# A change to a kernel

A Trainium2 kernel in Tile. Each change is traced through the code before it is run; then its result is given, and at the end why.

## The inputs

From the reference program:

~~~python
D_MODEL = 1024
BATCH = 1
SEQ = 1024
DEPTH = 1
DEC_BATCH = 8
DEC_SEQ = 4
PAST_LEN = 2048
PAGE_SIZE = 128
DN_HEADS = 4
DN_DK = 128
DN_DV = 128
CONV_W = 4
DN_CHUNK = 64
DN_QK = DN_HEADS * DN_DK
DN_V = DN_HEADS * DN_DV
CONV_DIM = 2 * DN_QK + DN_V
SW_GROUPS = ((128, 1), (512, 4), (2048, 16))
SW_HEADS = 4
SW_DH = 64
SW_W = SW_HEADS * SW_DH
SW_BLOCK = 128
IN_SIZES = (DN_QK, DN_QK, DN_V, DN_HEADS, DN_HEADS, DN_V) + (SW_W,) * (3 * len(SW_GROUPS))
IN_DIM = sum(IN_SIZES)
MIX_OUT = DN_V + SW_W
MEM_LEN = 256
MEM_HEADS = 4
MEM_DH = D_MODEL // MEM_HEADS
PEER_HEADS = 8
PEER_NKEYS = 128
PEER_N = PEER_NKEYS * PEER_NKEYS
PEER_DQ = 256
PEER_DHALF = PEER_DQ // 2
PEER_TOPK = 16
PEER_BLOCK = 128
NORM_EPS = 1e-6
kernel_name = 'hymba_deltanet_dilated_peer_step'
F32 = jnp.float32
~~~

The reference program's inputs, by name, type and shape:

~~~text
x_prompt: float32 [1, 1024, 1024]
x_sample: float32 [8, 4, 1024]
state_delta: float32 [1, 8, 4, 128, 128]
state_conv: float32 [1, 8, 3, 1536]
cache_win1: float32 [1, 8, 128, 2, 4, 64]
cache_win2: float32 [1, 8, 512, 2, 4, 64]
cache_win3: float32 [1, 8, 2048, 2, 4, 64]
cache_mem_kv: float32 [1, 8, 256, 2, 4, 256]
mem_prompt: float32 [1, 256, 1024]
g_mix: float32 [1, 1024]
w_in: float32 [1, 1024, 4360]
conv_w: float32 [1, 4, 1536]
a_log: float32 [1, 4]
dt_bias: float32 [1, 4]
g_onorm: float32 [1, 128]
w_out: float32 [1, 768, 1024]
g_memq: float32 [1, 1024]
g_memkv: float32 [1, 1024]
w_mq: float32 [1, 1024, 1024]
w_mkv: float32 [1, 1024, 2048]
w_mo: float32 [1, 1024, 1024]
g_ffn: float32 [1, 1024]
w_pq: float32 [1, 1024, 2048]
sub_keys: float32 [1, 8, 2, 128, 128]
expert_u: float32 [1, 16384, 1024]
expert_v: float32 [1, 16384, 1024]
g_final: float32 [1024]
~~~

## The kernel

This version passes the check below. Parts that the changes do not touch are left out, as marked.

~~~python
from contextlib import ExitStack
from itertools import chain
import numpy as np
import concourse.bacc as bacc
import concourse.bass as bass
import concourse.tile as tile
from concourse import bass_utils, mybir
from concourse._compat import with_exitstack
F32 = mybir.dt.float32
F32R = mybir.dt.float32r
BF16 = mybir.dt.bfloat16
I32 = mybir.dt.int32
U32 = mybir.dt.uint32
AF = mybir.ActivationFunctionType
ALU = mybir.AluOpType
AX = mybir.AxisListType
PSUM = bass.MemoryType.PSUM
DRAM = bass.MemoryType.DRAM
P = 128
D = 1024
KD = 8
NE = 16384
UT = 32
GI = 4
STEPS = (1, 5)
PACE = (1, 2, 2, 2, 2, 2, 2, 2, 2)
RATES = (3100, 3100, 2300, 2300)
EARLY = 28
NDT = 8
NTM = 5
SEQ = 1024
NS = 32
NB = 8
TD = 4
GROUPS = ((0, 256), (256, 512), (768, 256))
SG = 0
DG = 1
ND = GROUPS[DG][1]
COPIES = 4
WB = 3
NTK = 6
GAT = 4
EPS = 1e-6
DH = 64
NEG = -1.0e30
DILS = (1, 4, 16)
WBS = (128, 512, 2048)
LEVELS = (1, 2, 4, 8, 16, 32, 64)
CF_PARTS = (("ident", 128), ("tri", 128), ("mean", 1), ("triS", 32),
            ("sameS", 32), ("ones", 1), ("eps", 2), ("indb", 8))
CB_PARTS = (("bm", 256), ("iota16", 16), ("iota", 128), ("wm", 896), ("wmS", 480), ("lvl", 896), ("capT", 128), ("capN", 128), ("capTS", 32), ("capNS", 32), ("hh", 128))
def _offsets(parts):
    out, o = {}, 0
    for n, w in parts:
        out[n] = (o, w)
        o += w
    return out, o
CF_OFF, CF_N = _offsets(CF_PARTS)
CB_OFF, CB_N = _offsets(CB_PARTS)
def const_arrays():
    f = np.zeros((P, CF_N), np.float32)
    b = np.zeros((P, CB_N), np.float32)
    def cf(n):
        o, w = CF_OFF[n]
        return f[:, o:o + w]
    def cb(n):
        o, w = CB_OFF[n]
        return b[:, o:o + w]
    i = np.arange(P)
    cf("ident")[:] = np.eye(P)
    cf("tri")[:] = i[:, None] <= i[None, :]
    cb("capT")[:] = np.where(i[:, None] <= i[None, :], 0.0, NEG)
# ... lines 73 to 108 left out
class Kern:
    def __init__(self, ctx, tc, I, O):
        self.tc, self.nc, self.I, self.O = tc, tc.nc, I, O
        self.const = ctx.enter_context(tc.tile_pool(name="const", bufs=1))
        self.sb = ctx.enter_context(tc.tile_pool(name="sb", bufs=1))
        self.ps = ctx.enter_context(tc.tile_pool(name="ps", bufs=1, space=PSUM))
        self.dr = ctx.enter_context(tc.tile_pool(name="dr", bufs=1, space=DRAM))
# ... lines 116 to 119 left out
        self.gate = iter(())
        self.busy, self.calls = False, 0
        self.zq = []
    def mm(self, out, lhsT, rhs, **kw):
        x = self.nc.tensor.matmul(out, lhsT, rhs, **kw)
        n = int(np.prod(out.shape[1:]))
        self.work += max(n, 64) * (4 if rhs.dtype == F32 else 1)
        if self.work > self.rate:
            self.work -= self.rate
            traced = self.nc.cur_bb.bb.instructions
            x = next((traced[i] for i in range(len(traced) - 1, -1, -1) if traced[i].engine == mybir.EngineType.DVE))
            self.anchors.append(x)
    def paced(self, steps):
        it = iter(self.anchors)
        while True:
            x = next(it, None)
            with self.tc.issue_after(x) if x is not None else ExitStack():
                if next(steps, self) is self:
                    return
    def t(self, shape, tag, bufs, dt=F32):
        self.uid += 1
        return self.sb.tile(list(shape), dt, tag=tag, name=f"{tag}_{self.uid}", bufs=bufs)
    def p(self, shape, tag="ps", dt=F32):
        self.uid += 1
        bufs = {"ps": 2, "tp": 2, "po": 1, "dl": 3}[tag]
        return self.ps.tile(list(shape), dt, tag=tag, name=f"{tag}_{self.uid}", bufs=bufs)
    def tmp(self, shape=(P, 4, P), dt=F32):
        if int(np.prod(shape[1:])) <= P:
            return self.t(shape, "tms", 4, dt)
        return self.t(shape, "tmp", NTM, dt)
    def dtmp(self, shape=(P, 4, P), dt=F32):
        return self.t(shape, "dtm", NDT, dt)
    def small(self, shape, dt=F32):
        return self.t(shape, "small", 6, dt)
    def dsm(self, shape, dt=F32):
        return self.t(shape, "dsm", 11, dt)
    def sel(self, shape, dt=F32):
        return self.t(shape, "sel", 8, dt)
    def setup(self):
        nc, I = self.nc, self.I
        self.x0 = self.t((P, KD, GROUPS[0][1] + NS), "O", 1)
        self.load_x(0, self.x0)
        cf = self.const.tile([P, CF_N], F32, name="cf")
        nc.sync.dma_start(cf, I["cf"])
        self.C = {n: cf[:, o:o + w] for n, (o, w) in CF_OFF.items()}
        cb = self.const.tile([P, CB_N], BF16, name="cb")
        nc.gpsimd.dma_start(cb, I["cb"])
        self.CB = {n: cb[:, o:o + w] for n, (o, w) in CB_OFF.items()}
        identb = self.const.tile([P, P], BF16, name="identb")
        nc.vector.tensor_copy(identb, self.C["ident"])
        self.identb = identb
        gains = self.const.tile([P, 5, KD], F32, name="gains")
        nc.sync.dma_start(gains, I["gains"])
        self.gains = gains
        gon = self.const.tile([P, P], F32, name="gon")
        nc.sync.dma_start(gon, I["g_onorm"].to_broadcast([P, P]))
        self.gon = gon
        al = self.const.tile([P, 2, 4], F32, name="al")
        nc.sync.dma_start(al[:, 0], I["a_log"].to_broadcast([P, 4]))
        nc.sync.dma_start(al[:, 1], I["dt_bias"].to_broadcast([P, 4]))
        na = self.const.tile([P, 4], F32, name="na")
        nc.scalar.activation(na, al[:, 0], AF.Exp)
        nc.vector.tensor_scalar(na, na, -1.0, None, op0=ALU.mult)
        self.nega, self.dtb = na, al[:, 1]
        cw = self.const.tile([P, 12, 4], F32, name="cw")
        nc.sync.dma_start(cw, I["conv_w"])
        self.cw = cw
        hist = self.const.tile([P, 12, 3], F32, name="hist")
        nc.vector.memset(hist, 0.0)
        self.hist = hist
        S = self.const.tile([P, 4, P], F32, name="Sst")
        nc.vector.memset(S, 0.0)
        self.S = S
        self.hk = self.dr.tile([P, 2, P], F32, name="hk")
        self.hv = self.dr.tile([P, 256], F32, name="hv")
        self.kscr = [None] + [self.dr.tile([P, 2, SEQ], F32, name=f"kscr{g}") for g in (1, 2)]
        self.vscr = [None] + [self.dr.tile([2, P, 4, 256], F32, name=f"vscr{g}") for g in (1, 2)]
        self.hscr = self.dr.tile([SEQ + NS, D], F32, name="hscr")
        self.fscr = self.dr.tile([SEQ + NS, D], F32, name="fscr")
        self.gscr = self.dr.tile([ND // UT, P, P * UT], F32, name="gscr")
        self.tscr = self.dr.tile([2, P, KD, ND], F32, name="tscr")
        self.uscr = self.dr.tile([EARLY, P, ND], F32, name="uscr")
        self.mscr = self.dr.tile([2, P, 2048], F32, name="mscr")
# ... lines 203 to 228 left out
    def operand(self, a, n, kn=KD, tags=(("fr", 1, 3), ("acc", 1, 3), ("oh", 1, 2))):
        if self.gi:
            return ([a[:, k] for k in range(kn)],)
        hi, lo, k = [], self.t((P, kn, n), "A", 1, F32R), 0
        for tag, bufs, m in tags:
            m = min(m, kn - k)
            if m:
                x = self.t((P, m, n), tag, bufs, F32R)
                self.split(a[:, k:k + m, :n], x, lo[:, k:k + m, :n])
                hi += [x[:, j] for j in range(m)]
                k += m
        return hi, [lo[:, k] for k in range(kn)]
    @staticmethod
    def products(x, y):
        pairs = [(x[0], y[0])] if len(x) == 1 else [(x[0], y[0]), (x[0], y[1]), (x[1], y[0])]
        return [(u[k], v[k]) for u, v in pairs for k in range(len(u))]
    def contract(self, q, terms):
        for j, (x, y) in enumerate(terms):
            self.mm(q, x, y, start=j == 0, stop=j == len(terms) - 1)
    def sprinkle(self, k):
        if self.busy:
            return
        self.busy = True
        self.calls += 1
        for _ in range(k if k > 100 else STEPS[self.calls > 9]):
            next(self.gate, None)
        self.busy = False
    def norm_T(self, src, g, n, dst):
        nc, C = self.nc, self.C
        nb = -(-n // P)
# ... lines 259 to 280 left out
    def proj_T(self, w, a, n, m=P):
        q = self.p((P, n))
        self.contract(q[:m], [(x[:, :m], y[:, :n]) for x, y in self.products(w, a)])
        return q[:m]
    def mem_kv(self, a):
        nc, I, O = self.nc, self.I, self.O
        nc.sync.dma_start(a, I["memT"].rearrange("(k p) m -> p k m", p=P))
        self.norm_T(a, 2, 256, a)
        yield
        for i in range(4):
            for j in (i, 4 + i):
                ws = []
                for kh in range(2):
                    w = self.t((P, 4, 256), "zz", 2)
                    nc.sync.dma_start(w, I["w_mkv"][j][:, 4 * kh:4 * kh + 4])
                    ws.append(w)
                dst = self.tmp((P, 2, 256))
                for c in range(2):
                    cs = slice(c * P, (c + 1) * P)
                    q = self.p((P, 256))
                    for k in range(KD):
                        w = ws[k // 4][:, k % 4]
                        if j < 4:
                            self.mm(q, w[:, cs], a[:, k, :256], start=k == 0, stop=k == KD - 1)
                        else:
                            self.mm(q, a[:, k, cs], w, start=k == 0, stop=k == KD - 1)
                    nc.scalar.activation(dst[:, c], q, AF.Copy)
                if j < 4:
                    nc.sync.dma_start(O["p_memk"][:, 2 * i:2 * i + 2], dst)
                else:
                    nc.sync.dma_start(O["p_memv"].rearrange("(m p) c -> p m c", p=P)[:, :, i * 256:(i + 1) * 256], dst)
                nc.sync.dma_start(self.mscr[j // 4, :, i * 512:(i + 1) * 512], dst.rearrange("p a b -> p (a b)"))
            yield
    def load_x(self, gi, h):
        nc, I = self.nc, self.I
        t0, L = GROUPS[gi]
        nc.sync.dma_start(h[:, :, :L], I["xpT"].rearrange("(k p) t -> p k t", p=P)[:, :, t0:t0 + L])
        if gi == SG:
            nc.sync.dma_start(h[:, :, L:L + NS], I["xsT"].rearrange("(k p) t -> p k t", p=P))
    def gates(self, gi, L, n, a):
        nc, I = self.nc, self.I
        gb = self.t((P, 4, 2, 4), "gb", 1)
        w = self.t((P, KD, 8), "wab", 1)
        nc.sync.dma_start(w, I["w_ab"])
        ab = self.tmp((8, n))
        raw = [([x[:, k] for k in range(KD)],) for x in (w, a)]
        nc.scalar.activation(ab, self.proj_T(raw[0], raw[1], n, m=8), AF.Copy)
        nb = L // P
        q = self.p((P, 4, 8))
        x = self.small((P, 4, 8))
        if gi == SG:
            nc.vector.memset(x, 0.0)
        for b in range(nb):
            nc.tensor.transpose(q[:, b], ab[:, b * P:(b + 1) * P], self.C["ident"][:8, :8])
        nc.vector.tensor_copy(x[:, :nb], q[:, :nb])
        if gi == SG:
            nc.tensor.transpose(q[:NS, nb], ab[:, L:], self.C["ident"][:8, :8])
            nc.vector.tensor_copy(x[:NS, nb], q[:NS, nb])
            nb += 1
        x = x[:, :nb]
        nc.scalar.activation(gb[:, :nb, 1], x[:, :, 4:8], AF.Sigmoid)
        y = self.small((P, 4, 4))
        y = y[:, :nb]
        nc.vector.tensor_tensor(y, x[:, :, 0:4], self.dtb[:, None, :].to_broadcast([P, nb, 4]), op=ALU.add)
        e = self.small((P, 4, 4))
        e = e[:, :nb]
        nc.vector.tensor_scalar(e, y, -1.0, None, op0=ALU.mult)
        nc.vector.tensor_tensor(e, e, y, op=ALU.max)
        nc.scalar.activation(e, e, AF.Exp, scale=-1.0)
        nc.scalar.activation(e, e, AF.Ln, bias=1.0)
        nc.vector.scalar_tensor_tensor(e, y, 0.0, e, op0=ALU.max, op1=ALU.add)
        nc.vector.tensor_tensor(gb[:, :nb, 0], e, self.nega[:, None, :].to_broadcast([P, nb, 4]), op=ALU.mult)
        return gb
    def conv(self, gi, L, n, ch, q, y, stc, ncv):
        nc, cw = self.nc, self.cw
        pc = self.tmp((P, 3 + L + (56 if stc is not None else 0)))
        nc.gpsimd.tensor_copy(pc[:, 0:3], self.hist[:, ch])
        nc.scalar.activation(pc[:, 3:3 + L], q[:, :L], AF.Copy)
        nc.gpsimd.tensor_copy(self.hist[:, ch], pc[:, L:L + 3])
        acc = self.tmp((P, n))
        views = [(acc[:, :L], lambda j: pc[:, j:j + L])]
        if gi == SG:
            ps = pc[:, 3 + L:3 + L + 56].rearrange("p (b j) -> p b j", b=NB)
            nc.scalar.activation(ps[:, :, 3:7], q[:, L:].rearrange("p (b j) -> p b j", b=NB), AF.Copy)
            nc.gpsimd.tensor_copy(ps[:, :, 0:3], stc[:, ch])
            nc.gpsimd.tensor_copy(ncv[:, ch], ps[:, :, 4:7])
            views.append((acc[:, L:].rearrange("p (b j) -> p b j", b=NB), lambda j: ps[:, :, j:j + TD]))
        for av, xv in views:
            nc.scalar.activation(av, xv(0), AF.Copy, scale=cw[:, ch, 0:1])
            for j in range(1, 4):
                nc.vector.scalar_tensor_tensor(av, xv(j), cw[:, ch, j:j + 1], av, op0=ALU.mult, op1=ALU.add)
        nc.scalar.activation(y, acc, AF.Silu)
    def delta_in(self, gi, L, n, h, a, stc, ncv, qk_all, vz_all, vzs, ssp):
        nc, C = self.nc, self.C
        nb = L // P
        smp = gi == SG
        w, w2 = self.wtile("w_in", 2 * h), self.wtile("w_in", 2 * h + 1)
        qk = qk_all[:, :, h, :n]
        vz = vz_all[:, :, h]
        for c in range(2):
            self.conv(gi, L, n, 4 * c + h, self.proj_T(w[c], a, n), qk[:, c], stc, ncv)
        if gi == 0:
            zT = self.tmp((P, n))
            nc.scalar.activation(zT, self.proj_T(w2[1], a, n), AF.Copy)
        vT = self.tmp((P, n))
        self.conv(gi, L, n, 8 + h, self.proj_T(w2[0], a, n), vT, stc, ncv)
        zp = self.p((P, 4, P))
        if gi == 0:
            for b in range(nb + smp):
                m = P if b < nb else NS
                nc.tensor.transpose(zp[:m, b], zT[:, b * P:b * P + m], C["ident"])
        for b in range(nb if gi else 0):
            self.contract(zp[:, b], [(x[:, b * P:(b + 1) * P], y) for x, y in self.products(a, w2[1])])
        zt = self.tmp((P, 4, P))
        nc.scalar.activation(zt[:, :nb], zp[:, :nb], AF.Silu)
        nc.vector.tensor_tensor(vz[:, :nb, P:], zt[:, :nb], self.gon[:, None, :].to_broadcast([P, nb, P]), op=ALU.mult)
        if smp:
            nc.scalar.activation(zt[:NS, nb], zp[:NS, nb], AF.Silu)
            nc.vector.tensor_tensor(vzs[:NS, 1, h], zt[:NS, nb], self.gon[:NS], op=ALU.mult)
        vp = self.p((P, 4, P), "dl")
        for b in range(nb + smp):
            m = P if b < nb else NS
            nc.tensor.transpose(vp[:m, b], vT[:, b * P:b * P + m], C["ident"])
        nc.scalar.activation(vz[:, :nb, :P], vp[:, :nb], AF.Copy)
        if smp:
            nc.scalar.activation(vzs[:NS, 0, h], vp[:NS, nb], AF.Copy)
        for c in range(2):
            sq = self.tmp((P, n))
            nc.scalar.activation(sq, qk[:, c], AF.Square)
            for b in range(nb):
                self.mm(ssp[:, c, h, b:b + 1], sq[:, b * P:(b + 1) * P], C["ones"], start=True, stop=True)
            if smp:
                self.mm(ssp[:NS, c, h, nb:nb + 1], sq[:, L:], C["ones"], start=True, stop=True)
    def delta_l2(self, gi, L, n, qk, ssp):
        nc, C = self.nc, self.C
        nb = L // P
        smp = gi == SG
        ss = self.small((P, 2, 4, 4))
        for c, sc, bi in ((0, 128.0, 1), (1, 1.0, 0)):
            nc.scalar.activation(ss[:, c, :, :nb], ssp[:, c, :, :nb], AF.Sqrt, scale=sc, bias=C["eps"][:, bi:bi + 1])
            if smp:
                nc.scalar.activation(ss[:NS, c, :, nb], ssp[:NS, c, :, nb], AF.Sqrt, scale=sc, bias=C["eps"][:NS, bi:bi + 1])
        nc.vector.reciprocal(ss[:, :, :, :nb], ss[:, :, :, :nb])
        if smp:
            nc.vector.reciprocal(ss[:NS, :, :, nb], ss[:NS, :, :, nb])
        for h in range(4):
            for c in (1, 0):
                rb = self.p((P, n))
                for b in range(nb):
                    self.mm(rb[:, b * P:(b + 1) * P], ss[:, c, h, b:b + 1].to_broadcast([P, P]), C["ident"], start=True, stop=True)
                if smp:
                    self.mm(rb[:, L:], ss[:NS, c, h, nb:nb + 1].to_broadcast([NS, P]), C["ident"][:NS, :NS], start=True, stop=True)
                nc.vector.tensor_tensor(qk[:, c, h, :n], qk[:, c, h, :n], rb, op=ALU.mult)
    def delta_core(self, m, kT, qT, g, beta, tri, capT, capN, nlev):
        nc, C = self.nc, self.C
        nb = 4
# ... lines 437 to 457 left out
        G = self.p((P, nb, m), "dl")
        for h in range(nb):
            self.mm(G[:m, h, :], kT[:, h, :], kT[:, h, :], start=True, stop=True)
        L = gN
        for h in range(nb):
            nc.vector.scalar_tensor_tensor(L[:m, h, :], G[:m, h, :], beta[:, h:h + 1], gN[:m, h, :], op0=ALU.mult, op1=ALU.mult)
        A = self.p((P, nb, m), "dl")
# ... lines 465 to 468 left out
        def level(l):
            x = self.dtmp((P, nb, m))
            nc.vector.tensor_tensor(x[:m], L[:m], self.CB["lvl"][:m, None, l * P:l * P + m].to_broadcast([m, nb, m]), op=ALU.mult)
            return x
        def half(x, l, up):
            w = LEVELS[l]
            return x.rearrange("p h (s u j) -> p h s u j", u=2, j=w)[:, :, :, up]
        ident = C["ident"][:m, :m]
# ... lines 477 to 485 left out
        for l in range(1, nlev):
# ... lines 487 to 491 left out
            Y = self.p((P, nb, m), "dl")
# ... lines 493 to 513 left out
    def keys_decayed(self, m, kT, ek):
        nc = self.nc
        kp = self.p((P, 4, P), "dl")
        kd = self.dtmp((P, 4, P))
        for h in range(4):
            nc.tensor.transpose(kp[:m, h, :], kT[:, h, :], self.C["ident"])
        for h in range(4):
            nc.scalar.activation(kd[:m, h], kp[:m, h], AF.Copy, scale=ek[:m, h:h + 1])
        return kd
    def out_norm(self, m, o, zg, dst):
        nc, C = self.nc, self.C
# ... lines 525 to 534 left out
            nc.tensor.transpose(tp[:, h], on[:m, h], C["ident"][:m, :m])
        nc.scalar.activation(dst, tp, AF.Copy)
    def delta_block(self, b, qk, vz, gb, oT):
        nc, C, S = self.nc, self.C, self.S
# ... lines 539 to 542 left out
        dl = self.dsm((P, 4))
# ... lines 544 to 569 left out
        self.out_norm(P, os, vz[:, b, :, P:], oT[:, 0:4, bs])
    def delta_sample(self, L, qk, vzs, gb, oT):
        nc, C, I, O = self.nc, self.C, self.I, self.O
        m = NS
# ... lines 574 to 581 left out
        gi = self.dsm((P, 4, NB))
# ... lines 583 to 585 left out
        dl = self.dsm((P, 4, NB))
# ... lines 587 to 622 left out
        smp = gi == SG
# ... lines 624 to 657 left out
        nb, lq = (L // P, P) if g == 0 else (4, L // 4)
# ... lines 659 to 694 left out
    def win_outputs_p(self, g, kt, vt):
        nc, O = self.nc, self.O
        L = GROUPS[2][1]
# ... lines 698 to 713 left out
    def tokview(ap, g):
        if g == 0:
            return ap
        if g == 1:
            return ap.rearrange("p (i r) -> p r i", r=4)
        return ap.rearrange("p (i s c) -> p s i c", s=4, c=4)
    @staticmethod
    def blkview(ap, g):
        if g == 0:
            return ap
        if g == 1:
            return ap.rearrange("p (r i) -> p r i", r=4)
        return ap.rearrange("p (s i c) -> p s i c", s=4, c=4)
    @staticmethod
    def win_blocks(g, gi, nb):
        if g == 0:
            bs = [[0]] if gi == 0 else []
            o = len(bs)
            return bs + [list(range(b, min(b + 2, nb))) for b in range(o, nb, 2)]
        return [[0, 1], [2, 3]]
    def win_prompt(self, g, gi, L, wq, kt, vt, oT, run):
        nc, C = self.nc, self.C
# ... lines 736 to 738 left out
        nb, lq = (L // P, P) if g == 0 else (4, L // 4)
# ... lines 740 to 780 left out
                            nc.tensor.transpose(tp[:r, c, :], e[:lq, j, o:o + r], C["ident"][:lq, :lq])
# ... lines 782 to 793 left out
        nc, C = self.nc, self.C
# ... lines 795 to 800 left out
            nc.tensor.transpose(q[:, b, :], ml[:lq, b], C["ident"][:lq, :lq])
# ... lines 802 to 805 left out
            nc.tensor.transpose(q[:, b], rows[:, b * P:(b + 1) * P], C["ident"][:8, :8])
# ... lines 807 to 834 left out
    def diag(self, pr, t8, srcs):
        nc = self.nc
        z = self.tmp((P, 8, 64))
        nc.gpsimd.memset(z, 0.0)
        zf = z.rearrange("p t c -> p (t c)")
        for rows, hh, src in srcs:
            o = hh * NS + 8 * t8
            nc.vector.tensor_copy(zf[rows, o:o + 65 * 7 + 1:65], src[:, 8 * t8:8 * t8 + 8])
        return z
    def diag_b(self, srcs):
        nc = self.nc
        z = self.tmp((P, NB, 64))
        nc.gpsimd.memset(z, 0.0)
        for rows, hh, src in srcs:
            for b in range(NB):
                nc.vector.tensor_copy(z[rows, b, hh * NS + b * TD:hh * NS + (b + 1) * TD], src[:, b * TD:(b + 1) * TD])
        return z
# ... lines 852 to 881 left out
        nc, C, I = self.nc, self.C, self.I
# ... lines 883 to 885 left out
        nc.scalar.activation(e, s, AF.Exp, bias=nm[:, :1], accum_out=l[:, :1])
        tp = self.p((P, 2, P))
        pn = self.tmp((P, 2, P))
        nc.tensor.transpose(tp[:, 0, :], e[:, :P], C["ident"])
        nc.tensor.transpose(tp[:NS, 1, :], e[:, P:], C["ident"])
# ... lines 891 to 905 left out
        O, M, d = run
# ... lines 907 to 920 left out
        nc.scalar.activation(O, O, AF.Copy, scale=w[:, 0:1])
        nc.vector.scalar_tensor_tensor(O, op, w[:, 1:2], O, op0=ALU.mult, op1=ALU.add)
    def ztile(self):
        return self.zq.pop(0) if self.zq else self.t((P, 8, P), "zz", 2)
    def win_sample_out(self, L, run, oT):
        nc, C = self.nc, self.C
        O, _, d = run
        nc.vector.reciprocal(d, d)
        om = self.tmp((P, P))
        nc.vector.scalar_tensor_tensor(om, O, d, self.CB["hh"], op0=ALU.mult, op1=ALU.mult)
        tp = self.p((P, P))
        nc.tensor.transpose(tp, om, C["ident"])
        o2 = self.tmp((P, P))
        nc.scalar.activation(o2, tp, AF.Copy)
        for pr in range(2):
            nc.vector.tensor_tensor(oT[:, 4 + pr, L:], o2[:, pr * DH:pr * DH + NS], o2[:, pr * DH + NS:(pr + 1) * DH], op=ALU.add)
    def win_outputs_s(self, g, ks, vs):
        nc, C, O = self.nc, self.C, self.O
        tp = self.p((P, 2, P))
        kr = self.tmp((P, 2, P))
        for c in range(2):
            nc.tensor.transpose(tp[:NS, c, :], ks[:, c, :], C["ident"])
        nc.scalar.activation(kr[:NS], tp[:NS], AF.Copy)
        w = WBS[g]
        out = O[f"s_win{g}"]
        for b in range(NB):
            nc.sync.dma_start(out[b, w - TD:, 0, :], kr[b * TD:(b + 1) * TD].rearrange("p a b -> p (a b)"))
            nc.sync.dma_start(out[b, w - TD:, 1, :], vs[b * TD:(b + 1) * TD])
    def win_copies(self):
        for g in range(3):
            w = WBS[g]
            step = 256
            for b in range(NB):
                for r in range(0, w - TD, step):
                    e = min(r + step, w - TD)
                    yield self.O[f"s_win{g}"][b, r:e], self.I[f"cache_win{g}"][b, r + TD:e + TD]
    def copy_after(self, ins, count=COPIES):
        for _ in range(count):
            c = next(self.copies, None)
            if c is not None:
                with self.tc.issue_after(ins):
                    self.nc.sync.dma_start(*c)
    def add_proj(self, name, kn, src, n, h):
        nc = self.nc
        for i in range(4):
            ws = self.wtile(name, i, kn)
            for c in range(2):
                d = h[:, 2 * i + c, :n]
                nc.vector.tensor_tensor(d, d, self.proj_T(ws[c], src, n), op=ALU.add)
    def mem_attn(self, gi, L, n, a, h, mq):
        nc, C, I = self.nc, self.C, self.I
        nb = L // P
# ... lines 973 to 996 left out
                        nc.tensor.transpose(tp[:, m, j, :], e[:, j, m, :], C["ident"])
# ... lines 998 to 1004 left out
    def softmax_rows(self, s, e):
        nc = self.nc
        nn = s.shape[1]
        mx = self.small((P, nn))
        nc.vector.tensor_reduce(mx, s, axis=AX.X, op=ALU.max, negate=True)
        l = self.small((P, nn))
        for j in range(nn):
            nc.scalar.activation(e[:, j], s[:, j], AF.Exp, bias=mx[:, j:j + 1], accum_out=l[:, j:j + 1])
        nc.vector.reciprocal(l, l)
        for j in range(nn):
            nc.scalar.activation(e[:, j], e[:, j], AF.Copy, scale=l[:, j:j + 1])
    def mem_sample(self, L, mq):
        nc, C, I = self.nc, self.C, self.I
        bm = self.CB["bm"].rearrange("p (b t) -> p b t", b=NB)
        qz = []
        for hd in range(4):
            z = self.dtmp((P, 2, NB, NS))
            for c in range(2):
                nc.vector.tensor_tensor(z[:, c], mq[:, 2 * hd + c, None, L:L + NS].to_broadcast([P, NB, NS]), bm, op=ALU.mult)
            qz.append(z)
        s = self.p((P, 256), "po")
        for b in range(NB):
            ks = self.halves_load(I["cmk"][b].rearrange("p (x k) m -> p x k m", x=2), b)
            for hd in range(4):
                for c in range(2):
                    self.mm(s[hd * NS:(hd + 1) * NS], qz[hd][:, c, b], ks[hd // 2][:, 2 * (hd % 2) + c, :],
                                     start=b == 0 and c == 0, stop=b == NB - 1 and c == 1, skip_group_check=True)
        e = self.dtmp((P, 2, P))
        self.softmax_rows(s[:, None, :], e.rearrange("p a b -> p (a b)")[:, None, :])
        tp = self.p((P, 2, P), "dl")
        for m in range(2):
            nc.tensor.transpose(tp[:, m, :], e[:, m, :], C["ident"])
        pz = []
        for hd in range(4):
            z = self.dtmp((P, 2, NB, NS))
            for m in range(2):
                nc.vector.tensor_tensor(z[:, m], tp[:, m, None, hd * NS:(hd + 1) * NS].to_broadcast([P, NB, NS]), bm, op=ALU.mult)
            pz.append(z)
        o = self.p((P, 256), "po")
        for b in range(NB):
            vs = self.halves_load(I["cmv"][b], b)
            for hd in range(4):
                for m in range(2):
                    self.mm(o[hd * NS:(hd + 1) * NS], pz[hd][:, m, b], vs[m][:, hd], start=b == 0 and m == 0,
                                     stop=b == NB - 1 and m == 1, skip_group_check=True)
        os = self.dtmp((P, 2, P))
        nc.scalar.activation(os.rearrange("p a b -> p (a b)"), o, AF.Copy)
        tp2 = self.p((P, 2, P), "dl")
        for c in range(2):
            nc.tensor.transpose(tp2[:, c, :], os[:, c, :], C["ident"])
        for hd in range(4):
            nc.scalar.activation(mq[:, 2 * hd:2 * hd + 2, L:L + NS], tp2[:, :, hd * NS:(hd + 1) * NS], AF.Copy)
    def halves_load(self, src, b):
        r = []
        for x in range(2):
            j = (2 * b + x) % 8
            if j == 0:
                self.mem4 = self.t((P, 4, 4, 256), "A", 1)
            y = self.mem4[:, j] if j < 4 else self.t((P, 4, 256), ("wk", "wv")[j % 2], 2)
            self.nc.sync.dma_start(y, src[:, x])
            r.append(y)
        return r
    def top16(self, jobs):
        nc = self.nc
        for src, vals, idx, _ in jobs:
            nc.vector.max(out=vals[:, 0:8], in_=src)
        for src, vals, idx, _ in jobs:
            nc.vector.max_index(idx[:, 0:8], vals[:, 0:8], src)
        for src, vals, idx, w in jobs:
            nc.vector.match_replace(out=w, in_to_replace=vals[:, 0:8], in_values=src, imm_value=-3.0e38)
        for src, vals, idx, w in jobs:
            nc.vector.max(out=vals[:, 8:16], in_=w)
        for src, vals, idx, w in jobs:
            nc.vector.max_index(idx[:, 8:16], vals[:, 8:16], w)
    def peer_route(self, gi, L, n, f, hres):
        nc, C = self.nc, self.C
        nb = L // P
        blocks = [(P, b * P) for b in range(nb)] + ([(NS, L)] if gi == SG else [])
        nt = len(blocks)
        f = self.operand(f, n, tags=(("wk", 2, 3), ("wk", 2, 3), ("wv", 2, 2)))
        self.spare = "dtm", NDT, 512
        eid, gate = self.t((P, 8, nt, 16), "eid", 2, I32), self.t((P, nt, 8, 16), "gate", 2)
        for h in range(8):
            yield
            w = self.wtile("w_pq", h)
            sk = self.t((P, 2, P), "sk", 1)
# ... lines 1091 to 1093 left out
            for c in range(2):
                qt = self.tmp((P, n))
                nc.scalar.activation(qt, self.proj_T(w[c], f, n), AF.Copy)
                s = self.p((P, 4, P))
                st = self.tmp((P, 4, P))
                for b, (m, c0) in enumerate(blocks):
                    self.mm(s[:m, b, :], qt[:, c0:c0 + m], sk[:, c, :], start=True, stop=True)
                nc.scalar.activation(st[:, :nb], s[:, :nb], AF.Copy)
                if gi == SG:
                    nc.scalar.activation(st[:NS, nb], s[:NS, nb], AF.Copy)
# ... lines 1104 to 1111 left out
        for b, (m, c0) in enumerate(blocks):
            self.softmax_gate(m, gate[:, b])
        self.picks[gi] = [(eid[:, :, b], gate[:, b].rearrange("p h k -> p (h k)")) for b in range(nt)]
    def select(self, m, sv, si, eid, cv):
        nc, C = self.nc, self.C
        nb = sv.shape[1]
# ... lines 1118 to 1146 left out
        nc.vector.tensor_tensor(i12.rearrange("p n t k -> p (n t) k"), ohv[..., 0], ohv[..., 1], op=ALU.add)
        nc.vector.scalar_tensor_tensor(eid, i12[:, :, 0], 128.0, i12[:, :, 1], op0=ALU.mult, op1=ALU.add)
    def softmax_gate(self, m, cv):
        nc = self.nc
        mx = self.sel((P, 8))
        nc.vector.tensor_copy(mx[:m], cv[:m, :, 0])
        nc.vector.tensor_tensor(cv[:m], cv[:m], mx[:m, :, None].to_broadcast([m, 8, 16]), op=ALU.subtract)
        nc.scalar.activation(cv[:m], cv[:m], AF.Exp)
        sm = self.sel((P, 8))
        nc.vector.tensor_reduce(sm[:m], cv[:m], axis=AX.X, op=ALU.add)
        nc.vector.reciprocal(sm[:m], sm[:m])
        nc.vector.tensor_tensor(cv[:m], cv[:m], sm[:m, :, None].to_broadcast([m, 8, 16]), op=ALU.mult)
    def row(self):
        return self.t((P, D), "gat", GAT)
    def gather(self, src, idx, dst):
        return self.nc.gpsimd.indirect_dma_start(out=dst, out_offset=None, in_=src,
                                          in_offset=bass.IndirectOffsetOnAxis(ap=idx, axis=0))
    def experts(self, fr, eid, gate, acc):
        nc, I = self.nc, self.I
        hid = self.t((P, P), "hid", 1)[:, :gate.shape[1]]
        for s in range(gate.shape[1]):
            u = self.row()
            self.gather(I["expert_u"], eid[:, s // 16, s % 16:s % 16 + 1], u)
            nc.vector.tensor_tensor_reduce(out=u, in0=u, in1=fr, scale=1.0, scalar=0.0, op0=ALU.mult, op1=ALU.add,
                                           accum_out=hid[:, s:s + 1])
            yield
        nc.scalar.activation(hid, hid, AF.Gelu_apprx_tanh)
        nc.vector.tensor_tensor(hid, hid, gate, op=ALU.mult)
        yield from self.experts_v(eid, hid, acc)
    def split(self, x, hi, lo):
        nc = self.nc
        nc.scalar.activation(hi, x, AF.Copy)
        nc.vector.tensor_tensor(lo, x, hi.bitcast(F32), op=ALU.subtract)
    def gate_dense(self, route):
        nc, C = self.nc, self.C
        yield from route
        i1g, i2 = self.t((P, 2, ND), "vzs", 1), self.t((P, ND), "cv", 1)
        for b, (eid, gate) in enumerate(self.picks[DG]):
            c0, m = b * P, P
            x = self.dtmp((P, 2, P), I32)
            xf = self.dtmp((P, 2, P))
            for c, (op, v) in enumerate(((ALU.logical_shift_right, 7), (ALU.bitwise_and, 127))):
                nc.vector.tensor_scalar(x[:m, c].rearrange("p (h k) -> p h k", k=16), eid[:m], v, None, op0=op)
            nc.scalar.activation(xf[:m], x[:m], AF.Copy)
            q = self.p((P, 3, m), "dl")
            for c, y in enumerate((xf[:m, 0], gate[:m], xf[:m, 1])):
                nc.tensor.transpose(q[:, c], y, C["ident"][:m, :m])
            nc.scalar.activation(i1g[:, :, c0:c0 + m], q[:, :2], AF.Copy)
            nc.scalar.activation(i2[:, c0:c0 + m], q[:, 2], AF.Copy)
            yield
        for sub in range(ND // UT):
            st = self.t((P, P, UT), "C", 1)
            for t4 in range(0, UT, 4):
                r = min(4, UT - t4)
                o1, o2 = self.dtmp(), self.dtmp()
                for j in range(r):
                    t = sub * UT + t4 + j
                    i1, g = (i1g[:, c, t:t + 1] for c in range(2))
                    nc.scalar.activation(o2[:, j], self.CB["iota"], AF.Abs, bias=i2[:, t:t + 1], scale=-1.0)
                    nc.vector.tensor_scalar(o1[:, j], self.CB["iota"], i1, g, op0=ALU.is_equal, op1=ALU.mult)
                nc.scalar.activation(o2[:, :r], o2[:, :r], AF.Relu, scale=-1.0, bias=1.0)
                q = self.p((P, 4, P), "dl")
                for j in range(r):
                    self.mm(q[:, j], o2[:, j], o1[:, j], start=True, stop=True)
                nc.scalar.activation(st[:, :, t4:t4 + r].rearrange("p u t -> p t u"), q[:, :r], AF.Copy)
                yield
            nc.sync.dma_start(self.gscr[sub], st.rearrange("p u t -> p (u t)"))
    def expert_up(self, e, fh, fl):
        nc = self.nc
        u = self.t((P, KD, P), "wv", 2)
        nc.sync.dma_start(u, self.I["expert_uT"][e])
        uh, ul = self.t((P, KD, P), "wk", 2, F32R), self.t((P, KD, P), "zz", 2, F32R)
        self.split(u, uh, ul)
        q = self.p((P, ND))
        ops = [(x[:, k], y[:, k]) for x, y in ((uh, fh), (uh, fl), (ul, fh)) for k in range(KD)]
        for j, (x, y) in enumerate(ops):
            self.mm(q, x, y, start=j == 0, stop=j == len(ops) - 1)
        x = self.tmp((P, ND))
        nc.scalar.activation(x, q, AF.Gelu_apprx_tanh)
        return x
    def dense(self, route):
        nc, I = self.nc, self.I
        fl, fh = self.t((P, KD, ND), "B", 1, F32R), self.t((P, KD, ND), "C", 1, F32R)
        last = self.t((P, ND), "vzs", 1)
        for k in range(KD):
            x = self.tmp((P, ND))
            nc.sync.dma_start(x, self.tscr[0, :, k])
            self.split(x, fh[:, k], fl[:, k])
        self.rate = RATES[2]
        side = route
        early = {e: i for i, e in enumerate(e for e in range(P) if e * EARLY // P != (e + 1) * EARLY // P)}
        for e, i in early.items():
            for _ in range(PACE[i // 4] if i % 4 == 0 and i // 4 < len(PACE) else 0):
# ... lines 1240 to 1243 left out
        self.rate = RATES[3]
        accs = [self.p((P, ND), tag) for tag in ("tp", "tp", "dl", "dl", "dl", "po", "ps")]
        def gelu(e):
            if e not in early:
                return self.expert_up(e, fh, fl)
            x = self.tmp((P, ND))
            nc.sync.dma_start(x, self.uscr[early[e]])
            return x
# ... lines 1252 to 1284 left out
        return h
    def experts_v(self, eid, c, acc):
        nc = self.nc
        for s in range(c.shape[1]):
            v = self.row()
            self.gather(self.I["expert_v"], eid[:, s // 16, s % 16:s % 16 + 1], v)
            nc.vector.scalar_tensor_tensor(acc, v, c[:, s:s + 1], acc, op0=ALU.mult, op1=ALU.add)
            yield
    def finish(self, acc, out):
        nc = self.nc
        m = acc.shape[0]
        gf = self.t((P, D), "gat", GAT)[:m]
        nc.gpsimd.dma_start(gf, self.I["g_final"].to_broadcast([m, D]))
        junk = self.t((P, D), "gat", GAT)[:m]
        ss = self.t((P, 1), "fs", 2)[:m]
        nc.scalar.activation(junk, acc, AF.Square, accum_out=ss)
        nc.scalar.activation(ss, ss, AF.Sqrt, scale=1.0 / D, bias=self.C["eps"][:m, :1])
        nc.vector.reciprocal(ss, ss)
        nc.vector.scalar_tensor_tensor(acc, acc, ss, gf, op0=ALU.mult, op1=ALU.mult)
        nc.gpsimd.dma_start(out, acc)
    def finish_T(self, h):
        t0, L = GROUPS[DG]
        self.norm_T(h, 4, ND, h)
        for b in range(L // P):
            self.rows(h, b * P, P, self.O["y_p"], t0 + b * P)
    def store_rows(self, src, gi, scr):
        t0, L = GROUPS[gi]
        for b in range(L // P):
            self.rows(src, b * P, P, scr, t0 + b * P)
        if gi == SG:
            self.rows(src, L, NS, scr, SEQ)
    def rows(self, src, c0, m, scr, r0):
        nc = self.nc
        for q4 in range(2):
            q = self.p((P, 4, P))
            for k in range(4):
                nc.tensor.transpose(q[:m, k, :], src[:, 4 * q4 + k, c0:c0 + m], self.C["ident"])
            st = self.tmp()
            nc.scalar.activation(st[:m], q[:m], AF.Copy)
            nc.sync.dma_start(scr[r0:r0 + m, q4 * 512:(q4 + 1) * 512], st[:m].rearrange("p a b -> p (a b)"))
    def base(self, gi):
        nc, I, O, C = self.nc, self.I, self.O, self.C
        self.gi = gi
        self.spare = "gat", GAT, 1024
        smp = gi == SG
        t0, L = GROUPS[gi]
        nb = L // P
        n = L + (NS if smp else 0)
        if gi == 2:
            ah = self.t((P, 2, KD, n), "A", 1)
        a = self.x0 if gi == 0 else self.t((P, KD, n), "C", 1) if gi == 1 else ah[:, 0]
        if gi:
            self.load_x(gi, a)
        self.norm_T(a, 0, n, a)
        stc = ncv = None
        if smp:
            stc, ncv = (x for x in [self.t((P, 2, 12, NB, 3), "cv", 1)] for x in (x[:, 0], x[:, 1]))
            srun = self.t((P, P), "so", 1), self.t((P, 2), "sm", 1), self.t((P, 1), "sd", 1)
            nc.sync.dma_start(stc, I["state_conv"])
        gb = self.gates(gi, L, n, a)
        a = self.operand(a, n)
        run = []
        o, b = self.t((P, 6 * n + 1024 * smp), "O", 1), self.t((P, 4096 if gi == 2 else 8 * n + 1024 * smp), "B", 1)
        oT = o[:, :6 * n].rearrange("p (k t) -> p k t", k=6)
        qk = b[:, :8 * n].rearrange("p (c h t) -> p c h t", c=2, h=4)
        c = self.t((P, 4096), "A" if gi == 1 else "C", 1) if gi < 2 else b[:, 2048:]
        vz = c[:, :nb * 1024].rearrange("p (b h x) -> p b h x", b=nb, h=4)
        vzs = self.t((P, 2, 4, P), "vzs", 1) if smp else None
        self.zq = [x[:, w * n:].rearrange("p (b t) -> p b t", b=8) for x, w in ((o, 6), (b, 8))] if smp else []
        mem = self.mem_kv(c[:, 2048:].rearrange("p (k m) -> p k m", k=KD)) if gi == 0 else iter(())
        def windows(i):
            wq, kt, vt, ks, vs = self.win_proj(i, gi, L, n, a)
            self.win_prompt(i, gi, L, wq, kt, vt, oT, run)
            if smp:
                self.win_sample(i, self.s_scores(i, L, wq, ks), vs, srun)
        next(mem, None)
        ssp = self.p((P, 2, 4, 4), "dl")
        for h in range(4):
            self.delta_in(gi, L, n, h, a, stc, ncv, qk, vz, vzs, ssp)
        self.delta_l2(gi, L, n, qk, ssp)
        next(mem, None)
        for i in range(3):
            for j in (((0,), (1,), ()), ((0, 1), (2,), (3,)))[nb > 2][i]:
                self.delta_block(j, qk, vz, gb, oT)
            if i == 1 and smp:
                self.delta_sample(L, qk, vzs, gb, oT)
            windows(i)
            next(mem, None)
        if gi == 2:
            nc.sync.dma_start(O["p_convT"], self.hist)
            nc.sync.dma_start(O["p_delta"].rearrange("h k v -> k h v"), self.S)
        if smp:
            nc.sync.dma_start(O["s_convT"], ncv)
            self.win_sample_out(L, srun, oT)
# ... lines 1379 to 1397 left out
        return self.peer_route(gi, L, n, f, h)
    def peer(self, gi, sel):
        nc, O = self.nc, self.O
        t0, L = GROUPS[gi]
        for b in range(L // P):
            r0 = t0 + b * P
            fr = self.t((P, D), "fr", 1)
            nc.gpsimd.dma_start(fr, self.fscr[r0:r0 + P])
            acc = self.t((P, D), "acc", 1)
            nc.gpsimd.dma_start(acc, self.hscr[r0:r0 + P])
            yield from self.experts(fr, *sel[b], acc)
            self.finish(acc, O["y_p"][r0:r0 + P])
    def peer_samples(self, eid, gate):
        nc = self.nc
        m, r0 = NS, SEQ
        parts = P // m
        slots = P // parts
        e4, g4 = self.t((P, slots), "e4", 1, I32), self.t((P, slots), "g4", 1)
        fr, acc = self.t((P, D), "fr", 1), self.t((P, D), "acc", 1)
        nc.gpsimd.memset(acc, 0.0)
        nc.gpsimd.dma_start(acc[:m], self.hscr[r0:r0 + m])
        for j in range(parts):
            rows = slice(j * m, (j + 1) * m)
            heads = slice(j * 8 // parts, (j + 1) * 8 // parts)
            nc.vector.tensor_copy(e4[rows].rearrange("p (h k) -> p h k", k=16), eid[:m, heads])
            nc.vector.tensor_copy(g4[rows], gate[:m, j * slots:(j + 1) * slots])
            nc.gpsimd.dma_start(fr[rows], self.fscr[r0:r0 + m])
        e4 = e4.rearrange("p (h k) -> p h k", k=16)
        yield from self.experts(fr, e4, g4, acc)
        for j in range(1, parts):
            part = self.row()[:m]
            nc.scalar.activation(part, acc[j * m:(j + 1) * m], AF.Copy)
            nc.vector.tensor_tensor(acc[:m], acc[:m], part, op=ALU.add)
        self.finish(acc[:m], self.O["y_s"])
    def run(self):
        self.setup()
        self.copies = self.win_copies()
        self.picks = {}
        for gi in range(3):
            route = self.base(gi)
            if gi == 2:
                self.sprinkle(1000)
                self.finish_T(self.dense(route))
                break
            if gi == 0:
                for _ in route:
                    pass
                self.work, self.anchors = 0, []
            else:
                self.calls = 0
                self.rate = RATES[1]
                self.gate = self.gate_dense(route)
        self.paced(chain(self.peer(0, self.picks[0]), self.peer_samples(*self.picks[0][2]), self.peer(2, self.picks[2])))
def _tiles(w, m=P):
    k, n = w.shape
    return np.ascontiguousarray(w.reshape(k // P, P, n // m, m).transpose(2, 1, 0, 3))
def host_inputs(a):
    a = {k: np.asarray(v) for k, v in a.items()}
    r = {}
    r["cf"], r["cb"] = const_arrays()
    r["xpT"] = np.ascontiguousarray(a["x_prompt"][0].T)
    r["xsT"] = np.ascontiguousarray(a["x_sample"].reshape(NS, D).T)
    w = a["w_in"][0]
    cols = []
    for h in range(4):
# ... lines 1463 to 1498 left out
OUTS = {
# ... lines 1500 to 1527 left out
def hymba_kernel(ctx: ExitStack, tc: tile.TileContext, I, O):
    Kern(ctx, tc, I, O).run()
def kernel(**inputs):
    arrays = host_inputs(inputs)
    nc = bacc.Bacc("TRN2", target_bir_lowering=False, num_devices=1)
    I = {n: nc.dram_tensor(n, a.shape, mybir.dt.from_np(a.dtype), kind="ExternalInput").ap() for n, a in arrays.items()}
    O = {n: nc.dram_tensor(n, s, F32, kind="ExternalOutput").ap() for n, s in OUTS.items()}
    with tile.TileContext(nc, schedule_with_timeline_sim=True) as tc:
        hymba_kernel(tc, I, O)
    r = bass_utils.run_bass_kernel_spmd(nc, [arrays], core_ids=[0])
    return host_outputs(r.results[0])
~~~

## The check

Each version is built for the chip and then run in the instruction-level simulator with its race detector on. The run must end, and the outputs must be finite and agree with the reference within bounds. A version can fail by a data race, a semaphore race, a deadlock, NaN or inf, wrong values, a read of memory that it has not written, or a refusal by the build. The simulator fills memory that was never written with NaN and refuses most reads of bytes that still belong to an earlier tile. Tile gives a tile its slot at its first write; tiles of one tag take their slots in the order in which the code first writes them, while other ready work may be reordered; a deadlock over slots is found when the kernel is built.

## Change 1, to the kernel above

~~~diff
--- before.py
+++ after.py
@@ -33,7 +33,7 @@
 NB = 8
 TD = 4
 GROUPS = ((0, 256), (256, 512), (768, 256))
-SG = 0
+SG = 2
 DG = 1
 ND = GROUPS[DG][1]
 COPIES = 4
@@ -157,7 +157,7 @@
         return self.t(shape, "sel", 8, dt)
     def setup(self):
         nc, I = self.nc, self.I
-        self.x0 = self.t((P, KD, GROUPS[0][1] + NS), "O", 1)
+        self.x0 = self.t((P, KD, GROUPS[0][1]), "O", 1)
         self.load_x(0, self.x0)
         cf = self.const.tile([P, CF_N], F32, name="cf")
         nc.sync.dma_start(cf, I["cf"])
@@ -1057,10 +1057,8 @@
     def halves_load(self, src, b):
         r = []
         for x in range(2):
-            j = (2 * b + x) % 8
-            if j == 0:
-                self.mem4 = self.t((P, 4, 4, 256), "A", 1)
-            y = self.mem4[:, j] if j < 4 else self.t((P, 4, 256), ("wk", "wv")[j % 2], 2)
+            j = 2 * b + x
+            y = self.t((P, 4, 256), ("wk", "wv")[j % 2], 2)
             self.nc.sync.dma_start(y, src[:, x])
             r.append(y)
         return r
@@ -1180,37 +1178,35 @@
     def gate_dense(self, route):
         nc, C = self.nc, self.C
         yield from route
-        i1g, i2 = self.t((P, 2, ND), "vzs", 1), self.t((P, ND), "cv", 1)
         for b, (eid, gate) in enumerate(self.picks[DG]):
-            c0, m = b * P, P
+            i1g, i2 = self.t((P, 2, P), "i1", 1), self.t((P, P), "i2", 1)
             x = self.dtmp((P, 2, P), I32)
             xf = self.dtmp((P, 2, P))
             for c, (op, v) in enumerate(((ALU.logical_shift_right, 7), (ALU.bitwise_and, 127))):
-                nc.vector.tensor_scalar(x[:m, c].rearrange("p (h k) -> p h k", k=16), eid[:m], v, None, op0=op)
-            nc.scalar.activation(xf[:m], x[:m], AF.Copy)
-            q = self.p((P, 3, m), "dl")
-            for c, y in enumerate((xf[:m, 0], gate[:m], xf[:m, 1])):
-                nc.tensor.transpose(q[:, c], y, C["ident"][:m, :m])
-            nc.scalar.activation(i1g[:, :, c0:c0 + m], q[:, :2], AF.Copy)
-            nc.scalar.activation(i2[:, c0:c0 + m], q[:, 2], AF.Copy)
+                nc.vector.tensor_scalar(x[:, c].rearrange("p (h k) -> p h k", k=16), eid, v, None, op0=op)
+            nc.scalar.activation(xf, x, AF.Copy)
+            q = self.p((P, 3, P), "dl")
+            for c, y in enumerate((xf[:, 0], gate, xf[:, 1])):
+                nc.tensor.transpose(q[:, c], y, C["ident"])
+            nc.scalar.activation(i1g, q[:, :2], AF.Copy)
+            nc.scalar.activation(i2, q[:, 2], AF.Copy)
             yield
-        for sub in range(ND // UT):
-            st = self.t((P, P, UT), "C", 1)
-            for t4 in range(0, UT, 4):
-                r = min(4, UT - t4)
-                o1, o2 = self.dtmp(), self.dtmp()
-                for j in range(r):
-                    t = sub * UT + t4 + j
-                    i1, g = (i1g[:, c, t:t + 1] for c in range(2))
-                    nc.scalar.activation(o2[:, j], self.CB["iota"], AF.Abs, bias=i2[:, t:t + 1], scale=-1.0)
-                    nc.vector.tensor_scalar(o1[:, j], self.CB["iota"], i1, g, op0=ALU.is_equal, op1=ALU.mult)
-                nc.scalar.activation(o2[:, :r], o2[:, :r], AF.Relu, scale=-1.0, bias=1.0)
-                q = self.p((P, 4, P), "dl")
-                for j in range(r):
-                    self.mm(q[:, j], o2[:, j], o1[:, j], start=True, stop=True)
-                nc.scalar.activation(st[:, :, t4:t4 + r].rearrange("p u t -> p t u"), q[:, :r], AF.Copy)
-                yield
-            nc.sync.dma_start(self.gscr[sub], st.rearrange("p u t -> p (u t)"))
+            for sub in range(P // UT):
+                st = self.t((P, P, UT), "C", 1)
+                for t4 in range(0, UT, 4):
+                    o1, o2 = self.dtmp(), self.dtmp()
+                    for j in range(4):
+                        t = sub * UT + t4 + j
+                        i1, g = (i1g[:, c, t:t + 1] for c in range(2))
+                        nc.scalar.activation(o2[:, j], self.CB["iota"], AF.Abs, bias=i2[:, t:t + 1], scale=-1.0)
+                        nc.vector.tensor_scalar(o1[:, j], self.CB["iota"], i1, g, op0=ALU.is_equal, op1=ALU.mult)
+                    nc.scalar.activation(o2, o2, AF.Relu, scale=-1.0, bias=1.0)
+                    q = self.p((P, 4, P), "dl")
+                    for j in range(4):
+                        self.mm(q[:, j], o2[:, j], o1[:, j], start=True, stop=True)
+                    nc.scalar.activation(st[:, :, t4:t4 + 4].rearrange("p u t -> p t u"), q, AF.Copy)
+                    yield
+                nc.sync.dma_start(self.gscr[b * (P // UT) + sub], st.rearrange("p u t -> p (u t)"))
     def expert_up(self, e, fh, fl):
         nc = self.nc
         u = self.t((P, KD, P), "wv", 2)
@@ -1344,13 +1340,13 @@
         gb = self.gates(gi, L, n, a)
         a = self.operand(a, n)
         run = []
-        o, b = self.t((P, 6 * n + 1024 * smp), "O", 1), self.t((P, 4096 if gi == 2 else 8 * n + 1024 * smp), "B", 1)
+        o, b = self.t((P, 6 * n + 1024 * smp), "O", 1), self.t((P, 8 * n + 2048 * (gi == 2)), "B", 1)
         oT = o[:, :6 * n].rearrange("p (k t) -> p k t", k=6)
         qk = b[:, :8 * n].rearrange("p (c h t) -> p c h t", c=2, h=4)
-        c = self.t((P, 4096), "A" if gi == 1 else "C", 1) if gi < 2 else b[:, 2048:]
+        c = self.t((P, 4096), "A" if gi == 1 else "C", 1) if gi < 2 else b[:, 8 * n:]
         vz = c[:, :nb * 1024].rearrange("p (b h x) -> p b h x", b=nb, h=4)
         vzs = self.t((P, 2, 4, P), "vzs", 1) if smp else None
-        self.zq = [x[:, w * n:].rearrange("p (b t) -> p b t", b=8) for x, w in ((o, 6), (b, 8))] if smp else []
+        self.zq = [x[:, w * n:].rearrange("p (b t) -> p b t", b=8) for x, w in ((o, 6),)] if smp else []
         mem = self.mem_kv(c[:, 2048:].rearrange("p (k m) -> p k m", k=KD)) if gi == 0 else iter(())
         def windows(i):
             wq, kt, vt, ks, vs = self.win_proj(i, gi, L, n, a)
@@ -1447,7 +1443,7 @@
                 self.calls = 0
                 self.rate = RATES[1]
                 self.gate = self.gate_dense(route)
-        self.paced(chain(self.peer(0, self.picks[0]), self.peer_samples(*self.picks[0][2]), self.peer(2, self.picks[2])))
+        self.paced(chain(self.peer(0, self.picks[0]), self.peer(2, self.picks[2]), self.peer_samples(*self.picks[2][2])))
 def _tiles(w, m=P):
     k, n = w.shape
     return np.ascontiguousarray(w.reshape(k // P, P, n // m, m).transpose(2, 1, 0, 3))
~~~

### Trace

1. The hunks, in order:
 - `SG = 0` becomes `SG = 2`: the 32 sample columns ride with group 2. Group 0 has n = 256, group 1 has n = 512, group 2 has L = 256, nb = 2, n = 288.
 - `self.x0` (tag "O") loses its 32 sample columns.
 - `halves_load` drops `mem4` on tag "A" and uses only "wk" and "wv", two slots each.
 - `gate_dense`: the "vzs" and "cv" tiles become per-block "i1" and "i2" tiles. The sub loop nests under b, and the store index becomes `b * (P // UT) + sub`.
 - `base`: the "B" tile size becomes `8 * n + 2048 * (gi == 2)`, `c` starts at `8 * n`, and `zq` has one view instead of two.
 - `run`: `peer_samples` moves after `peer(2)` and reads `picks[2][2]`.

2. Loading. Group 0 has `a = self.x0`, 256 columns, and `load_x(0, ...)` writes `h[:, :, :256]`. The sample branch is off at gi = 0. For gi = 2, `ah = self.t((P, 2, KD, n), "A", 1)` has n = 288, and `load_x` writes columns 0:256 and then `h[:, :, L:L + NS]` = 256:288. All 288 columns read by `norm_T` and the projections have a writer.

3. `halves_load`. Is a slot overwritten too early? For b = 0, x = 0 goes to "wk" and x = 1 to "wv". b = 1 takes the second slot of each, and b = 2 waits until the matmuls of b = 0 release theirs. b = 7 is the same. The caller holds only the two tiles of the current b, so two slots per tag cannot lock up. The old "A" tile could not have been used here, since `ah` lives in A in group 2. That edit is consistent.

4. `gate_dense`. Trip b = 0: `i1`, `i2` are written fully from `q[:, :2]` and `q[:, 2]`. sub = 0..3 gives t from 0 to 127, within 128 columns. Stores go to gscr 0..3. Trip b = 3 stores gscr 12..15, and gscr has ND // UT = 16 entries. The next b first writes the single-slot "i1" after the last reader, which the code issues earlier in the same generator, so no cycle arises. Moving off "vzs" and "cv" matters: group 2 now holds `vzs` and `stc`/`ncv` there while this generator is advanced. Tag "C" has no group 2 user in the printed part of `base`, because `c` is cut from `b`. This closes.

5. The views in `base` for gi = 2. `b` has 8·288 + 2048 = 4352 words. `qk` takes 0:2304, and `c = b[:, 2304:]` is 2048 words, equal to `nb * 1024`. `o` has 6·288 + 1024 = 2752 words, and the view from 1728 holds 8·128 = 1024. For group 0, `c` is 4096 words in "C": `vz` takes 0:2048 and mem_kv 2048:4096. No overlap. `ztile` falls back to two "zz" slots after one pop. The left-out lines of s_scores decide how many are live together, so that stays unjudged.

6. Space. "A" rises from 4096 to 4608 words (2048 bytes), "B" from 4096 to at least 4352 (at least 1024 bytes), and "i1" plus "i2" add 1024 + 512 bytes: at least 4608 bytes more per partition. "O" keeps its 3072-word maximum from group 1. The total depends on tiles in left-out win_proj, wtile and select lines and cannot be formed, so a refusal for space stays possible but unshown.

7. `gates` at gi = 2: `x` is memset, `q[:, 0:2]` and `q[:NS, 2]` are transposed from `ab[:, 0:256]` and `ab[:, 256:288]`, then copied. Block 2 has a writer before its copy, because both branches test `gi == SG`. Conv is alike: its `ps` area of 56 words and the `stc` history are guarded by `gi == SG`, and pc has 3 + 256 + 56 words.

8. `delta_in` has two kinds of test: `smp = gi == SG` and `if gi == 0`. Is the sample part of z still produced? At gi = 2, smp is True and nb = 2.
 - `zp = self.p((P, 4, P))` opens a fresh PSUM tile of four 128-column blocks.
 - `if gi == 0: for b in range(nb + smp): ... nc.tensor.transpose(zp[:m, b], ...)` is skipped. It is the only loop over zp that includes the sample block.
 - `for b in range(nb if gi else 0): self.contract(zp[:, b], ...)` runs b = 0 and b = 1 only, covering columns 0:256 of the tile.
 - `nc.scalar.activation(zt[:NS, nb], zp[:NS, nb], AF.Silu)` stands under `if smp`. It reads `zp[:32, 2]`, columns 256:384.
 No line between allocation and this read writes block 2. In the passing version SG = 0 made both tests true in the same group, so trip b = 2 with m = 32 wrote it.

9. Could a matmul into blocks 0 and 1 fill block 2? Each contraction writes one 128-column output. The Trainium skill's PSUM page says `first_mm` clears bits over the bank and leaves the data alone, so block 2 receives no data. Its bytes belong to an earlier "ps" tile such as a projection result of `proj_T`, or were never written. The simulator refuses the first. This happens at h = 0 of group 2, on every schedule, since zp never gets that writer.

10. The rest of `delta_in`: `vp` uses `range(nb + smp)`, so `vp[:32, 2]` is written by the transpose of `vT[:, 256:288]` before its copy. `ssp[:NS, c, h, 2]` is written by a matmul under `if smp`. `delta_l2` reads only those. Only z lacks its sample block.

11. `run`. `eid` has two slots over three groups, so group 2's tile needs group 0's or group 1's released. `peer(0)` reads group 0's picks first in the chain, and the samples no longer hold them: 512 steps instead of 576 must precede the release. Anchors from groups 1 and 2 do not shrink. `picks[2]` has nt = 3 entries, so index 2 is valid. `hscr` and `fscr` rows from SEQ are stored at gi = 2 if the hidden tail of base uses `store_rows`, whose sample branch tests `gi == SG`. No earlier fault shows here.

12. Weighing: the unwritten `zp[:NS, 2]` read is certain on any schedule. A space refusal would be met earlier but rests on a sum that the printed lines do not give. The forecast is a failure by reading PSUM bytes that this tile never wrote, in `delta_in` of group 2.

Verdict before the run: it reads memory that it has not written, or goes out of bounds (chance of passing: 3 in 100).

### Result

The version read memory that it had not written, or went out of bounds.

~~~text
RuntimeError: Attempt to read data for psum tensor ps_1800_9145 (id: 563) accessed memory that's potentially conflicting with
  - ps_1762_8955 (line 145, id: 559)
  - ps_1793_9092 (line 145, id: 561)
~~~

## Trying a fix

Step 8 found this fault, likely the one reported: `ps_1800_9145` fits its `zp`, whose block 2 is read by the `smp` Silu without a writer. `ps_1762_8955` and `ps_1793_9092` are earlier `"ps"` tiles on those bytes. The non-zero-group loop must also contract the sample columns.

~~~diff
--- before.py
+++ after.py
@@ -390,6 +390,7 @@
                 m = P if b < nb else NS
                 nc.tensor.transpose(zp[:m, b], zT[:, b * P:b * P + m], C["ident"])
-        for b in range(nb if gi else 0):
-            self.contract(zp[:, b], [(x[:, b * P:(b + 1) * P], y) for x, y in self.products(a, w2[1])])
+        for b in range(nb + smp if gi else 0):
+            m = P if b < nb else NS
+            self.contract(zp[:m, b], [(x[:, b * P:b * P + m], y) for x, y in self.products(a, w2[1])])
         zt = self.tmp((P, 4, P))
         nc.scalar.activation(zt[:, :nb], zp[:, :nb], AF.Silu)
~~~

In group 2 the loop now runs b = 0, 1, 2; the last trip contracts columns 256:288 into `zp[:32, 2]`, exactly what the Silu reads. Group 1 keeps its four full trips and group 0 its transposes. No tile is added, and the earlier blocks' sums are finished before bits are cleared. The build already passed, so slots and space hold; a later fault in left-out group tests remains the main risk. Chance of passing: 77 in 100.

The patched version passed the check.

The run confirms the patch: group 2's sample columns now reach `zp[:32, 2]`, and the outputs agree with the reference; the patched version was not run on a chip. It cures the fault, because the z values are really computed. Nothing of the change is given up, and the added contraction is work that the samples need. The message does not name the Python variable, but the lines that differ only add the missing writes to `zp`, and the refusal is gone, so `ps_1800_9145` was a `zp` of group 2.

## Why change 1 failed

The deciding rule is the check's own: the simulator refuses most reads of bytes that still belong to an earlier tile, and it refused this one. The missing writer comes from the code. Before the change, `SG = 0` put the sample block in the group that takes the transposes, so both tests held together.

The result on a chip would be wrong too: the Trainium skill's PSUM page says bytes a matmul does not write keep their old data, readable by ScalarE. Stale values would enter `vzs` as the sample z gate (not run).

The trace in hindsight. Step 8 decided it, by pairing `if gi == 0` with `smp = gi == SG`. Step 9 gave both possible states of the bytes; the run met the earlier-tile one.

Step 3's words that the old "A" tile "could not have been used" rest on left-out lines of `base`, which decide how long `ah` lives. Step 11 rests on them for the `hscr` and `fscr` stores. Its figure of 576 steps is false: `peer_samples` copies `eid` and `gate` into `e4` and `g4` before its first yield, and its 64 steps read only those copies. The release therefore needed 513 steps before the change and needs 512 after it, which leaves the step's conclusion standing. Step 5 left the number of live "zz" tiles open and step 6 left the space total open. The patched version passed, which settles both for this check, along with the `eid` slot order.

To carry over. When a constant moves work from one group to another, list every branch that tests the group by a literal, such as `gi == 0`, beside those that test the constant. For each block read under the second kind, find the line that writes it in the new group.
